# A change to a kernel

A Trainium2 kernel in raw Bass. Each change is traced through the code before it is run; then its result is given, and at the end why.

## The inputs

From the reference program:

~~~python
D_MODEL = 1024
BATCH = 1
SEQ = 1024
DEPTH = 2
CHUNK = 64
N_META = 16
S5_WIDTH = D_MODEL // 2
S5_GROUP = 16
S5_GROUPS = S5_WIDTH // S5_GROUP
S5_STATE = 64
S5_DT_MIN = 1e-3
S5_DT_MAX = 1e-1
DA_HEADS = 4
DA_HEAD_DIM = 64
DA_WIDTH = DA_HEADS * 2 * DA_HEAD_DIM
Q_BLOCK = 128
D_RNN = 1280
LRU_BLOCKS = 10
LRU_BLOCK_W = D_RNN // LRU_BLOCKS
CONV_WIDTH = 4
LRU_C = 8.0
N_GROUPS = 4
EXPERTS_PER_GROUP = 8
N_EXPERTS = N_GROUPS * EXPERTS_PER_GROUP
TOP_K_FINE = 2
D_EXPERT = 512
EXPERT_BLOCK = 128
ALPHA = (2 * DEPTH) ** 0.25
BETA = (8 * DEPTH) ** -0.25
LN_EPS = 1e-5
NEG_INF = -1e30
kernel_name = "hybrid_s5_diffattn_rglru_hmoe_block"
F32 = jnp.float32
~~~

## The kernel

This version passes the check below. Parts that the changes do not touch are left out, as marked.

~~~python
from contextlib import ExitStack
import numpy as np
import concourse.bass as bass
from concourse import mybir
P = 128
F32 = mybir.dt.float32
I32 = mybir.dt.int32
U32 = mybir.dt.uint32
ALU = mybir.AluOpType
ACT = mybir.ActivationFunctionType
AX_X = mybir.AxisListType.X
ds = bass.ds
D = 1024
KD = D // P
N_META = 16
SEQ = 1024
T = N_META + SEQ
TILES = [(0, N_META)] + [(N_META + P * i, P) for i in range(SEQ // P)]
NT = len(TILES)
DEPTH = 2
ALPHA = (2 * DEPTH) ** 0.25
LN_EPS = 1e-5
# ... lines 23 to 25 left out
HEADS = 4
HEAD_DIM = 64
LAM_INIT = 0.2
NEG = -1e30
LEAP = 4
STEPS = T // LEAP
# ... lines 32 to 35 left out
NE = GROUPS * PER_GROUP
# ... lines 37 to 43 left out
class Place:
    def __init__(self, nc, start):
        self.nc, self.at = nc, start
    def __call__(self, name, shape, dt=F32):
        self.at = (self.at + 31) // 32 * 32
        t = self.nc.alloc_sbuf_tensor_at(name, [P] + shape, dt, offset=self.at)
        self.at += int(np.prod(shape)) * 4
        assert self.at <= self.nc.sbuf_usable_end, (name, self.at)
        return t
class Order:
    def __init__(self, eng, sem):
        self.eng, self.sem, self.base, self.k = eng, sem, 0, 0
    def __call__(self, ins, wait=True):
# ... lines 57 to 63 left out
        self.outer, self.per = self.base + self.k, per
# ... lines 65 to 68 left out
def bc(ap, n):
    return ap.unsqueeze(2).to_broadcast([ap.shape[0], ap.shape[1], n])
# ... lines 71 to 74 left out
        def _(pool):
            pool.memset(K.ident[:], 0.0).then_inc(made, 1)
            pool.wait_ge(made, 1)
            pool.affine_select(out=K.ident[:], in_=K.ident[:], compare_op=ALU.not_equal, fill=1.0, base=0,
                               pattern=[[-1, P]], channel_multiplier=1).then_inc(made, 1)
            pool.wait_ge(made, 2)
def s5_and_projections(nc, K, A):
    yT, qT, kT, v_rows = K.yT, K.qT, K.kT, K.v_rows
# ... lines 83 to 93 left out
    at = Place(nc, K.free_loop)
    u = at("s5_u", [S5_PAIRS, STEPS])
    loop_at = at.at
    X = [[at(f"s5_x{b}{c}", [4, 2, WIN + 1]) for c in range(2)] for b in range(2)]
# ... lines 98 to 112 left out
    S = lambda n: small[n][:]
# ... lines 114 to 118 left out
    sem = lambda n: K.sem("s5_" + n)
# ... lines 120 to 125 left out
     h_ready, y_ready, y_copied, glu_ready, sig_done, out_done, tokens_ready, dve_order, pool_order) = map(sem, (
        "a_ready", "a_copied", "w_re_ready", "w_im_ready", "w_turned", "w_copied", "dd_ready", "lag_ready", "lag_copied",
        "bu_ready", "bu_used", "g_ready", "h_ready", "y_ready", "y_copied", "glu_ready", "sig_done", "out_done", "tokens_ready", "dve_order",
        "pool_order"))
# ... lines 130 to 150 left out
    by_token = lambda t: t.rearrange("p (c j) -> p j c", j=LEAP)
    with ExitStack() as ctx:
        psum = lambda n: ctx.enter_context(nc.psum_tensor(n, [P, 512], F32))
        pa, py = [psum(f"s5_pa{i}") for i in range(2)], [psum(f"s5_py{i}") for i in range(2)]
        pb_all = ctx.enter_context(nc.psum_tensor("s5_pb", [P, 4, 512], F32))
        pb = [pb_all[:, i, :] for i in range(4)]
        block = ctx.enter_context(nc.Block())
        @block.sync
        def _(sp):
            for i in range(NT):
                src = meta if i == 0 else x[P * (i - 1):P * i, :]
                sp.dma_start(rows_of(i), src).then_inc(x_loaded[i], 16)
            sp.dma_start(ring[1][:], w_in[:, :, 512:1024]).then_inc(w_loaded[1], 16)
            sp.wait_ge(a_ready, N_U)
            sp.dma_start(ring[0][:], w_in[:, :, 1024:1536]).then_inc(w_loaded[2], 16)
            sp.wait_ge(a_ready, N_U + N_QK // 2)
            sp.dma_start(ring[1][:], w_in[:, :, 1536:2048]).then_inc(w_loaded[3], 16)
            sp.wait_ge(a_ready, N_U + N_QK)
            sp.dma_start(w_glu[:, 0:4, :], A["l0_s5_w_glu"].rearrange("(k p) c -> p k c", p=P)).then_inc(w_loaded[4], 16)
# ... lines 170 to 283 left out
        def _(act):
# ... lines 285 to 297 left out
            def turn(i):
                t0, m = TILES[i]
                act.wait_ge(x_turned, i + 1)
                for h in range(2):
                    act.copy(hT[:, 4 * h:4 * h + 4, :, t0 // LEAP:(t0 + m) // LEAP],
                             pb[2 * (i % 2) + h].rearrange("p (k t) -> p k t", k=4)[:, :, 0:m].rearrange("p k (c j) -> p k j c", j=LEAP)).then_inc(hT_copied, 1)
# ... lines 304 to 318 left out
            for c in range(2):
                for two in range(2):
                    rows = slice(64 * two, 64 * two + 64)
                    src = py[c][rows, :].rearrange("p (s two h) -> p s two h", two=2, h=16)[:, :, two, :]
                    act.mul(CA[rows, :, 0, c, 16 * two:16 * two + 16], src, (1.0, -1.0)[c]).then_inc(c_ready, 1)
            for s in range(S5_PAIRS):
                act.wait_ge(a_ready, s + 1)
                act.copy(u[:, s, :], pa[s % 2][:, 0:STEPS]).then_inc(a_copied, 1)
            for q in range(4):
                for c in range(2):
                    act.wait_ge(w_turned, 2 * q + c + 1)
                    act.copy(w_lhs[:, 4 * q:4 * q + 4, c, :], py[c][:].rearrange("p (s m) -> p s m", s=4)).then_inc(w_copied, 1)
            def bu(st):
                pass
            def lags(_):
                act.wait_ge(m_cleared, 1)
                for q in range(4):
                    act.wait_ge(lag_ready, q + 1)
                    lag = py[q % 2][:].rearrange("p (s d h) -> p s d h", s=4, d=LEAP)
                    for r in range(LEAP):
                        rows = slice(32 * r, 32 * r + 32)
                        act.copy(Mt[rows, 4 * q:4 * q + 4, LEAP - 1 - r:LEAP, :], lag[rows, :, 0:r + 1, :]).then_inc(lag_copied, 1)
            def chunk(n):
                f, j = n // LEAP, n % LEAP
                act.wait_ge(a_ready, N_U + n + 1)
                if f >= HEADS:
# ... lines 345 to 351 stand in the diff
                    act.activation(by_token(yT[:, t, :])[:, jo, :], py[jo % 2][:, 0:STEPS], ACT.Gelu_apprx_tanh).then_inc(y_copied, 1)
            def v(i):
                m = TILES[i][1]
                n = N_U + N_QK + i
                if i == 0:
                    act.wait_ge(h_ready, S5_STEPS)
                act.wait_ge(a_ready, n + 1)
                act.copy(v_rows[0:m, i, :], pa[n % 2][0:m, :]).then_inc(a_copied, 1)
            def glu(j):
# ... lines 361 to 363 left out
                for f in range(4):
                    act.wait_ge(glu_ready, 4 * j + f + 1)
                    act.activation(gate[:, f, o:o + c], pb[f][:, 0:c], ACT.Sigmoid, bias=b_glu[:, f:f + 1]).then_inc(sig_done, 1)
            for name, i in schedule():
                {"bu": bu, "lags": lags, "chunk": chunk, "y": y, "v": v, "glu": glu}[name](i)
            act.wait_ge(a_copied, N_U + N_QK + NT)
        @block.vector
        def _(dve):
            do = Order(dve, dve_order)
# ... lines 373 to 432 left out
            for two in range(2):
                rows = slice(64 * two, 64 * two + 64)
# ... lines 435 to 437 left out
            def square(cur, nxt):
                do(tt(msq[:, 0, :], cur[:, 0, :], cur[:, 0, :], ALU.mult), wait=False)
                do(tt(msq[:, 1, :], cur[:, 1, :], cur[:, 1, :], ALU.mult), wait=False)
                do(tt(msq[:, 2, :], cur[:, 0, :], cur[:, 1, :], ALU.mult))
                do(tt(nxt[:, 0, :], msq[:, 0, :], msq[:, 1, :], ALU.subtract), wait=False)
                do(tt(nxt[:, 1, :], msq[:, 2, :], msq[:, 2, :], ALU.add))
# ... lines 444 to 516 left out
        def _(pool):
# ... lines 518 to 531 left out
            for two in range(2):
                rows = slice(64 * two, 64 * two + 64)
                tt(w_state[rows, 1, :, :, 16 * two:16 * two + 16], by_state(g1)[rows], by_state(g2)[rows], ALU.add).then_inc(w_im_ready, 1)
# ... lines 535 to 537 left out
            for half in range(2):
                k0 = 1 + 2 * half
                power = lambda c: Ap[:, k0:k0 + 2, c, :].rearrange("p k s -> p s k").unsqueeze(3).to_broadcast([P, S5_PAIRS, 2, 32])
                out_of = lambda c: CA[:, :, 0, c, :].unsqueeze(2).to_broadcast([P, S5_PAIRS, 2, 32])
                for c, op in ((0, ALU.add), (1, ALU.subtract)):
                    do(tt(by_power(g1), out_of(c), power(0), ALU.mult), wait=False)
                    do(tt(by_power(g2), out_of(1 - c), power(1), ALU.mult))
                    do(tt(CA[:, :, k0:k0 + 2, c, :], by_power(g1), by_power(g2), op))
            pool.sem_inc(ca_ready, 1)
            for st in range(S5_STEPS):
                b, p0 = (st // 2) % 2, 2 * (st % 2)
                G = [X[b][c][:, p0:p0 + 2, :, 0:WIN] for c in range(2)]
                cj, sj = (t[:, 2 * st:2 * st + 2, 0:WIN].unsqueeze(2).to_broadcast([P, 2, 2, WIN]) for t in (cs, sn))
                pool.wait_ge(g_ready, st + 1)
                do(tt(tg[0][:], G[1], sj, ALU.mult), wait=False)
                do(tt(tg[1][:], G[0], sj, ALU.mult))
                do(tt(G[0], G[0], cj, ALU.mult), wait=False)
                do(tt(G[1], G[1], cj, ALU.mult))
                do(tt(G[0], G[0], tg[0][:], ALU.subtract), wait=False)
# ... lines 557 to 596 stand in the diff
            with nc.allow_non_contiguous_dma(reason="small parameters"):
                for i, n in enumerate(("lq1", "lk1", "lq2", "lk2")):
                    sp.dma_start(lq[i][:], A["l0_da_" + n].rearrange("(a d) -> a d", a=1).to_broadcast([P, HEAD_DIM])).then_inc(loaded, 16)
                sp.dma_start(g[:], A["l0_da_subln_g"].rearrange("(p a) -> p a", a=1)).then_inc(loaded, 16)
            load_w_out(sp, K, 0)
        @block.gpsimd
        def _(pool):
            pool.memset(hide[:], 0.0).then_inc(hide_made, 1)
# ... lines 605 to 823 stand in the diff
class Norm:
    def __init__(self, nc, K, name, at):
        self.K, self.nc = K, nc
        self.st, self.mv, self.ve, self.sd = (at(f"{name}_{n}", [w]) for n, w in (
            ("stats", 12), ("mean_var", 2), ("var_eps", 1), ("dev", 1)))
        self.rs, self.nm = at(name + "_rec_dev", [2]), at(name + "_neg_mean", [2])
        self.gain, self.bias = at(name + "_gain", [D]), at(name + "_bias", [D])
        self.var_ready, self.dev_ready, self.scales_ready, self.xn_ready, self.gained, self.h_ready, self.params = (
            K.sem(f"{name}_{n}") for n in ("var_ready", "dev_ready", "scales_ready", "xn_ready", "gained", "h_ready", "params"))
    def load(self, sp, gain, bias):
        for t, src in ((self.gain, gain), (self.bias, bias)):
            sp.dma_start(t[:], src.rearrange("(a d) -> a d", a=1).to_broadcast([P, D])).then_inc(self.params, 16)
    def statistics(self, dve, do, i):
        m = TILES[i][1]
# ... lines 838 to 841 left out
        dve.tensor_scalar(self.ve[0:m, :], self.mv[0:m, 1:2], LN_EPS, None, ALU.add).then_inc(self.var_ready, 1)
    def scales(self, dve, do, i):
        m, b = TILES[i][1], i % 2
# ... lines 845 to 847 left out
        do(dve.reciprocal(self.rs[0:m, b:b + 1], self.sd[0:m, :]))
        dve.tensor_scalar(self.nm[0:m, b:b + 1], self.mv[0:m, 0:1], self.rs[0:m, b:b + 1], -1.0, ALU.mult, ALU.mult).then_inc(self.scales_ready, 1)
# ... lines 850 to 856 left out
        act.activation(z, z, ACT.Identity, scale=self.rs[0:m, b:b + 1], bias=self.nm[0:m, b:b + 1]).then_inc(self.xn_ready, 1)
# ... lines 858 to 875 left out
def load_w_out(sp, K, layer):
    w, loaded = K.w_out[layer], K.w_out_loaded[layer]
# ... lines 878 to 880 left out
def project_and_norm(nc, K, A, layer, slices, at, residual):
    L = f"l{layer}"
# ... lines 883 to 886 left out
    sem = lambda n: K.sem(f"{L}_out_{n}")
    w_out, w_loaded = K.w_out[layer], K.w_out_loaded[layer]
    r_loaded, res_loaded = sem("r_loaded"), [sem("res_loaded0"), sem("res_loaded1")]
    o_ready, z_done, order, turned, hT_ready, lg_ready, lg_done, stored = map(sem, (
        "o_ready", "z_done", "order", "turned", "hT_ready", "lg_ready", "lg_done", "stored"))
    with ExitStack() as ctx:
        po = [[ctx.enter_context(nc.psum_tensor(f"{L}_po{b}{h}", [P, 512], F32)) for h in range(2)] for b in range(2)]
        pt = [ctx.enter_context(nc.psum_tensor(f"{L}_pt{h}", [P, 4, P], F32)) for h in range(2)]
        pl = ctx.enter_context(nc.psum_tensor(f"{L}_pl", [P, 36], F32))
        block = ctx.enter_context(nc.Block())
# ... lines 897 to 916 left out
        def _(pe):
# ... lines 918 to 923 left out
            def turn(i):
                m = TILES[i][1]
                pe.wait_ge(norm.h_ready, i + 1)
                for k in range(KD):
                    last = pe.transpose(pt[k // 4][:, k % 4, 0:m], K.H[0:m, i, P * k:P * k + P], K.ident[0:m, 0:m])
                last.then_inc(turned, 1)
# ... lines 930 to 951 left out
        def _(act):
            for i in range(NT + 1):
                if i >= 1:
                    m = TILES[i - 1][1]
                    act.wait_ge(turned, i)
                    for h in range(2):
                        act.copy(hT[:, 4 * h:4 * h + 4, 0:m], pt[h][:, :, 0:m]).then_inc(hT_ready, 1)
                if i < NT:
                    norm.act(act, i)
# ... lines 961 to 985 left out
        def _(pool):
            for i in range(NT - 1):
                norm.add_bias(pool, i)
HALF = 64
# ... lines 990 to 993 left out
NOVER = 30
NCOL = MAIN + NOVER
MAX_HALVES = T // HALF
NO_ROW = 1.0e6
UNITS, EARLY_UNITS = 8, 6
# ... lines 999 to 1007 left out
        self.big, self.rank, self.column, self.x, self.at = big, rank, column, x, at
# ... lines 1009 to 1018 left out
    seen, last = [], {}
# ... lines 1020 to 1025 left out
        last[it.e] = n
    return items, seen, last
def expert_buffers(nc, K, layer):
    L = f"l{layer}"
    at = Place(nc, K.base)
    E = K.E = Kept(nc)
# ... lines 1032 to 1035 left out
    E.loaded = [nc.alloc_semaphore(f"{L}_unit_loaded{i}") for i in range(UNITS)]
# ... lines 1037 to 1049 left out
def route(nc, K, layer):
    L = f"l{layer}"
    expert_buffers(nc, K, layer)
    at = Place(nc, K.E.free - (UNITS - EARLY_UNITS) * KD * F * 4)
    n = lambda name, shape, dt=F32: at(f"{L}_rt_{name}", shape, dt)
    iota, slots, rev, thr, tok = n("iota", [P]), n("slots", [P]), n("rev", [8]), n("thr", [MAX_HALVES]), n("tok", [NT])
    tri, ones, valid, lower = n("tri", [P]), n("ones", [P]), n("valid", [NT]), n("lower", [1])
    cm, vm, dif, G, v4 = n("cm", [NT]), n("vm", [NT]), n("dif", [NT, 4]), n("G", [NT, 4]), n("v4", [NT, 4])
    pg, f48, sel, v8 = n("pg", [NT]), n("f48", [NT, 4, 8]), n("sel", [NT, 8]), n("v8", [NT, 8])
    top = [n("top1", [NT]), n("top2", [NT])]
# ... lines 1060 to 1066 left out
    sq = n("sq", [NE, NE])
    places = n("places", [2, NT, NE])
    qf, add = n("qf", [NT, NE]), n("add", [NT, NE])
# ... lines 1070 to 1073 left out
    ov = n("ov", [NOVER])
    ind, ind2 = (t[:].rearrange("p i j -> p (i j)")[:, 0:NOVER * NE].rearrange("p (i j) -> p i j", j=NE) for t in (Pm, sq))
    sem = lambda x: K.sem(f"{L}_rt_{x}")
    made, order, exp_in, exp_done, m_ready, cum_ready, r_ready, r_used, tab_ready, ranked = map(sem, (
# ... lines 1078 to 1080 left out
    with nc.psum_tensor(L + "_p_cum", [P, 2, 512], F32) as pc, nc.psum_tensor(L + "_p_tab", [P, 3, NCOL], F32) as ptab, nc.Block() as block:
        @block.sync
        def _(sp):
            sp.wait_ge(ranked, 1)
            for u in range(EARLY_UNITS):
                if u % 3 == 0:
                    e = rank_register(sp, K, u // 3)
                load_unit(sp, K.E, u, e, K.E.loaded[u])
        @block.gpsimd
        def _(pool):
            kw = dict(allow_small_or_imprecise_dtypes=True)
# ... lines 1092 to 1105 left out
        def _(act):
            act.wait_ge(exp_in, 1)
            act.activation(dif[:], dif[:], ACT.Exp).then_inc(exp_done, 1)
            act.wait_ge(exp_in, 2)
            act.activation(e2[:], e2[:], ACT.Exp).then_inc(exp_done, 1)
# ... lines 1111 to 1123 left out
        def _(dve):
# ... lines 1125 to 1197 left out
            by_token = lambda v: v[:].unsqueeze(1).to_broadcast([P, NT, NE])
# ... lines 1199 to 1225 left out
            for h in range(2):
                rows = slice(HALF * h, HALF * h + HALF)
# ... lines 1228 to 1244 left out
def main_experts(nc, K, layer):
    L = f"l{layer}"
    E = K.E
    at = Place(nc, E.free)
    n = lambda name, shape, dt=F32: at(f"{L}_ex_{name}", shape, dt)
    K.ex = ex = {}
# ... lines 1251 to 1263 left out
    sem = lambda x: K.sem(f"{L}_main_{x}")
    pair = lambda x: [sem(x + "0"), sem(x + "1")]
    gathered, scattered = map(pair, ("gathered", "scattered"))
    x_turned, xT_a, xT_v, g_ready, u_ready, silu_done, hid_done, h_turned, hT_ready, ya_ready, yv_ready, y_a, y_v, paced = map(sem, (
        "x_turned", "xT_a", "xT_v", "g_ready", "u_ready", "silu_done", "hid_done", "h_turned", "hT_ready", "ya_ready", "yv_ready",
        "y_a", "y_v", "paced"))
    with ExitStack() as ctx:
        psum = lambda x, s: ctx.enter_context(nc.psum_tensor(f"{L}_main_{x}", s, F32))
        pg, pu, ph = psum("pg", [P, 512]), psum("pu", [P, 512]), psum("ph", [P, 4, P])
        px, py = [psum(f"px{i}", [P, 4, P]) for i in range(2)], [psum(f"py{i}", [P, 512]) for i in range(2)]
        block = ctx.enter_context(nc.Block())
# ... lines 1275 to 1442 left out
def over_experts(nc, K, layer):
    L = f"l{layer}"
# ... lines 1445 to 1448 left out
    sem = lambda x: K.sem(f"{L}_over_{x}")
    pair = lambda x: [sem(x + "0"), sem(x + "1")]
    loaded = [pair(x) for x in ("g_loaded", "u_loaded", "d_loaded")]
    gathered, scattered = map(pair, ("gathered", "scattered"))
    x_turned, xT_a, xT_v, g_ready, u_ready, silu_done, hid_done, h_turned, hT_ready, y_ready, y_a, idx_done, paced, over_done = map(sem, (
        "x_turned", "xT_a", "xT_v", "g_ready", "u_ready", "silu_done", "hid_done", "h_turned", "hT_ready", "y_ready",
        "y_a", "idx_done", "paced", "over_done"))
    with ExitStack() as ctx:
        psum = lambda x, s: ctx.enter_context(nc.psum_tensor(f"{L}_over_{x}", s, F32))
        pg, pu, ph, py = psum("pg", [P, 256]), psum("pu", [P, 256]), psum("ph", [P, 2, P]), psum("py", [P, 512])
        px = [psum(f"px{i}", [P, 4, P]) for i in range(2)]
        block = ctx.enter_context(nc.Block())
# ... lines 1461 to 1477 left out
        def _(sp):
            def step(i, j, par):
                e = sp.value_load(K.over[0:1, ds(j, 1)], min_val=0, max_val=NE - 1)
                if not (isinstance(j, int) and j < 2):
                    sp.wait_ge(y_ready, j - 1)
                for kind in range(3):
                    load_unit(sp, E, 3 * par + kind, e, loaded[kind][par])
            each(sp, step)
# ... lines 1486 to 1534 left out
        def _(act):
            def step(i, j, par):
                act.wait_ge(x_turned, j + 1)
                act.copy(xT[par][:, 0:4, 0:HALF], px[0][:, :, 0:HALF]).then_inc(xT_a, 1)
                act.wait_ge(g_ready, j + 1)
                act.activation(sil[:, 0:256], pg[:], ACT.Silu).then_inc(silu_done, 1)
                act.wait_ge(y_ready, j + 1)
                act.wait_ge(idx_done, 3 * j + 3)
                act.mul(yb[par][:, 0:512], py[:], gc[par][:, 0:1]).then_inc(y_a, 1)
            each(act, step)
        @block.vector
        def _(dve):
            def step(i, j, par):
                dve.wait_ge(x_turned, j + 1)
                dve.tensor_copy(xT[par][:, 4:8, 0:HALF], px[1][:, :, 0:HALF]).then_inc(xT_v, 1)
                dve.wait_ge(u_ready, j + 1)
                dve.wait_ge(silu_done, j + 1)
                dve.tensor_tensor(hid[par][:, 0:256], sil[:, 0:256], pu[:], ALU.mult).then_inc(hid_done, 1)
                dve.wait_ge(h_turned, j + 1)
                dve.tensor_copy(hT[:, 0:2, :], ph[:]).then_inc(hT_ready, 1)
            each(dve, step)
def combine_and_norm(nc, K, A, layer):
    L, lastl = f"l{layer}", layer == DEPTH - 1
    at = Place(nc, K.base)
    K.hT = None if lastl else at("h2T", [KD, T])
# ... lines 1560 to 1562 left out
    sem = lambda n: K.sem(f"{L}_cb_{n}")
    y_loaded = [sem(f"y_loaded{i}") for i in range(YB)]
    y_summed, z_done, order, turned, hT_ready, stored = map(sem, ("y_summed", "z_done", "order", "turned", "hT_ready", "stored"))
    with ExitStack() as ctx:
        pt = [[ctx.enter_context(nc.psum_tensor(f"{L}_cpt{b}{h}", [P, 4, P], F32)) for h in range(2)] for b in range(2)]
        block = ctx.enter_context(nc.Block())
        @block.sync
        def _(sp):
            norm.load(sp, A[L + "_ln2_g"], A[L + "_ln2_b"])
            for i in range(1 if lastl else 0, NT):
                t0, m = TILES[i]
                sp.wait_ge(norm.h_ready, i + 1)
                out = K.out[t0 - N_META:t0 - N_META + m, :] if lastl else K.h2_dram[t0:t0 + m, :]
                sp.dma_start(out, K.H[0:m, i, :]).then_inc(stored, 16)
            sp.wait_ge(stored, 16 * (NT - 1 if lastl else NT))
# ... lines 1578 to 1606 left out
        def _(pe):
            if not lastl:
                for i in range(NT):
                    m = TILES[i][1]
                    pe.wait_ge(norm.h_ready, i + 1)
                    if i >= 2:
                        pe.wait_ge(hT_ready, 2 * (i - 1))
                    for k in range(KD):
                        last = pe.transpose(pt[i % 2][k // 4][:, k % 4, 0:m], K.H[0:m, i, P * k:P * k + P], K.ident[0:m, 0:m])
                    last.then_inc(turned, 1)
# ... lines 1617 to 1637 left out
    at = Place(nc, K.free_hT)
    K.y1T = at("y1T", [NB, T])
    K.free_y1T = at.at
# ... lines 1641 to 1650 left out
    sem = lambda n: K.sem("lru_" + n)
    loaded, w_loaded = sem("loaded"), [sem("w_loaded0"), sem("w_loaded1")]
# ... lines 1653 to 1661 left out
        pa = [ctx.enter_context(nc.psum_tensor(f"lru_pa{i}", [P, 512], F32)) for i in range(2)]
        block = ctx.enter_context(nc.Block())
# ... lines 1664 to 1704 left out
        def _(pe):
            with pe.Fori(0, NB // 2) as i:
                for par in range(2):
                    products(pe, i, 2 * i + par, par)
# ... lines 1709 to 1727 left out
        def _(act):
            for counted in (rec_copied, gelu_done, sig_done):
                act.sem_inc(counted, 1)
            act.wait_ge(z_in, 1)
            act.activation(m1[:], m1[:], ACT.Exp, scale=-1.0).then_inc(z_exp, 1)
            with act.Fori(0, NB // 2) as i:
                for par in range(2):
                    acts(act, 2 * i + par, par)
# ... lines 1736 to 1800 left out
    def sem(self, name):
        self.sems.append(self.nc.alloc_semaphore(name))
        return self.sems[-1]
# ... lines 1804 to 1807 left out
def hybrid_block_kernel(nc, A, out):
    K = Kept(nc)
    K.A = A
    K.out = out.rearrange("a b d -> (a b) d")
    scratch = lambda n, rows: nc.dram_tensor(n, [rows, D], F32, kind="Internal").ap()
    K.h1_dram, K.h2_dram, K.y_dram = scratch("h1_rows", T), scratch("h2_rows", T), scratch("expert_rows", 2 * T)
    at = Place(nc, nc.sbuf_base)
    K.ident, K.logits = at("ident", [P]), at("logits", [NT, 36])
    K.tok_idx, K.half_row, K.gates = at("tok_idx", [NCOL], U32), at("half_row", [NCOL], U32), at("gates", [NCOL])
    K.x_idx, K.big_row, K.big_gate = at("x_idx", [N_X], U32), at("big_row", [N_BIG], U32), at("big_gate", [N_BIG])
    K.rank_expert, K.over = at("rank_expert", [NE], I32), at("over", [NOVER + 1], I32)
    K.base = at.at
    H_BYTES = NT * D * 4
    K.h_at = (nc.sbuf_usable_end - H_BYTES) // 32 * 32
    K.H = nc.alloc_sbuf_tensor_at("H", [P, NT, D], F32, offset=K.h_at)
    W_BYTES = [KD * D * 4, NB * D * 4]
    K.w_out0_at, K.w_out1_at = ((K.h_at - w) // 32 * 32 for w in W_BYTES)
    K.w_out = [Place(nc, K.w_out0_at)("w_out0", [KD, D]), Place(nc, K.w_out1_at)("w_out1", [NB, D])]
    K.w_out_loaded = [nc.alloc_semaphore(f"w_out{i}_loaded") for i in range(2)]
    at = Place(nc, K.base)
    K.yT = at("yT", [4, T])
    K.free_yT = at.at
    K.qT, K.kT, K.v_rows = at("qT", [HEADS, T]), at("kT", [HEADS, T]), at("v_rows", [NT, 512])
    K.free_loop = at.at
# ... lines 1832 to 1848 left out
    K.free_hT = K.base + KD * T * 4
# ... lines 1850 to 1872 left out
~~~

## The check

Each version is built for the chip and then run in the instruction-level simulator with its race detector on. The run must end, and the outputs must be finite and agree with the reference within bounds. A version can fail by a data race, a semaphore race, a deadlock, NaN or inf, wrong values, a read of memory that it has not written, or a refusal by the build. The simulator fills memory that was never written with NaN and refuses most reads of bytes that still belong to an earlier tile.

## Change 1, to the kernel above

~~~diff
--- before.py
+++ after.py
@@ -345,7 +345,7 @@
                     act.wait_ge(bu_ready, K_NEEDS[f - HEADS])
                 if n == 0:
                     act.wait_ge(lag_ready, 4)
-                act.copy(by_token((qT if f < HEADS else kT)[:, f % HEADS, :])[:, j, :], pa[n % 2][:, 0:STEPS]).then_inc(a_copied, 1)
+                act.mul(by_token((qT if f < HEADS else kT)[:, f % HEADS, :])[:, j, :], pa[n % 2][:, 0:STEPS], -HEAD_DIM ** -0.5 if f < HEADS else 1.0).then_inc(a_copied, 1)
             def y(t):
                 for jo in range(LEAP):
                     act.wait_ge(y_ready, LEAP * t + jo + 1)
@@ -557,40 +557,39 @@
                 do(tt(G[1], G[1], tg[1][:], ALU.add))
                 pool.sem_inc(h_ready, 1)
 def attention(nc, K, A):
-    at = Place(nc, K.free_loop)
+    at, top = Place(nc, K.free_loop), Place(nc, K.h_at)
     K.daT = at("daT", [HEADS, T])
     K.free_da = at.at
-    top = Place(nc, K.h_at)
-    v_rows = K.v_rows
-    probs = [[top(f"prob{b}{c}", [T]) for c in range(2)] for b in range(2)]
-    w = at("w_rows", [T])
-    tail_sb = at("scores_tail_sb", [2, N_META])
-    mx2, l2 = at("row_max2", [2]), at("row_sum2", [2, 2])
-    wT = at("w_cols", [NT, P])
+    PROBS, LAG = 3, 2
+    probs = [[at(f"prob{b}{c}", [T]) for c in range(2)] for b in range(PROBS)]
+    w = [top(f"w_rows{i}", [T]) for i in range(2)]
+    wT = [at(f"w_cols{i}", [NT, P]) for i in range(2)]
+    tail_sb, mx2 = at("scores_tail_sb", [2, N_META]), at("row_min2", [2])
+    l2 = at("row_sum2", [2, 2])
+    mn, l, r, nl = at("row_min", [4]), at("row_sum", [PROBS, 2]), at("row_rec", [4, 2]), at("row_nl", [2])
     hide, ones = at("hide", [P]), at("ones64", [64])
     lq = [at(f"lq{i}", [HEAD_DIM]) for i in range(4)]
-    ldot, lexp, nlam = at("ldot", [2]), at("lexp", [2]), at("nlam", [1])
-    prod = at("lprod", [HEAD_DIM])
-    mx, nb, r, nl = at("row_max", [2]), at("row_bias", [2]), at("row_rec", [2]), at("row_nl", [1])
-    sums = [at(f"row_sum{b}", [2]) for b in range(2)]
+    ldot, lexp, nlam, prod = at("ldot", [2]), at("lexp", [2]), at("nlam", [1]), at("lprod", [HEAD_DIM])
+    sq, ss, rs, g = at("o_sq", [2, P]), at("o_ss", [NT, HEADS]), at("o_rs", [NT, HEADS]), at("subln", [1])
     assert at.at <= K.w_out0_at
-    o_sb, sq = top("o_rows", [NT, 512]), top("o_sq", [2 * P])
-    ss, rs, g = top("o_ss", [NT * HEADS]), top("o_rs", [NT * HEADS]), top("subln", [1])
-    scale = HEAD_DIM ** -0.5
+    o_sb = top("o_rows", [NT, 512])
     sem = lambda n: K.sem("da_" + n)
-    (loaded, hide_made, lam_ready, s_ready, nb_ready, exp_done, w_ready, tp_ready, tp_copied, o_ready, o_copied,
-     dve_order, lexp_done, tp_clear, met, tail_done) = map(sem, (
-        "loaded", "hide_made", "lam_ready", "s_ready", "nb_ready", "exp_done", "w_ready", "tp_ready",
-        "tp_copied", "o_ready", "o_copied", "dve_order", "lexp_done", "tp_clear", "met", "tail_done"))
-    GRP = [i // 4 + 1 for i in range(NT)]
-    TPH = sum(GRP)
-    WIDE = 1024
-    tp_at = lambda qi: sum(GRP[:qi])
+    (loaded, hide_made, lam_ready, lexp_done, s_ready, mn_ready, exp_done, w_ready, turned, turned_a, turned_v, o_ready, o_copied,
+     squared, dve_order, tail_done) = map(sem, (
+        "loaded", "hide_made", "lam_ready", "lexp_done", "s_ready", "mn_ready", "exp_done", "w_ready", "turned", "turned_a",
+        "turned_v", "o_ready", "o_copied", "squared", "dve_order", "tail_done"))
+    ms_ready, sd_ready, on_ready, oT_ready, oT_copied, g_ready = map(sem, ("ms_ready", "sd_ready", "on_ready", "oT_ready", "oT_copied", "g_ready"))
+    WIDE, PER = 1024, 4
+    units = [(hd, qi) for hd in range(HEADS - 1) for qi in range(NT)] + [(HEADS - 1, qi) for qi in reversed(range(NT))]
+    U = len(units)
+    groups = [-(-(qi + 1) // PER) for _, qi in units]
+    first_group = [sum(groups[:u]) for u in range(U + 1)]
+    tails = [sum(qi == NT - 1 for _, qi in units[:u]) for u in range(U + 1)]
     with ExitStack() as ctx:
-        S = [ctx.enter_context(nc.psum_tensor(f"scores{c}", [P, WIDE], F32)) for c in range(2)]
-        tail = ctx.enter_context(nc.psum_tensor("scores_tail", [P, 2, N_META], F32))
-        tps = [ctx.enter_context(nc.psum_tensor(f"tp{i}", [P, 4, P], F32)) for i in range(2)]
-        po = ctx.enter_context(nc.psum_tensor("po", [P, 512], F32))
+        S = [ctx.enter_context(nc.psum_tensor(f"scores{i}", [P, WIDE], F32)) for i in range(3)]
+        tp = ctx.enter_context(nc.psum_tensor("turned_w", [P, PER, P], F32))
+        out_bank = ctx.enter_context(nc.psum_tensor("weighed", [P, 512], F32))
+        po, tail = out_bank[:, 0:P], out_bank[:, P:P + 2 * N_META].rearrange("p (c n) -> p c n", c=2)
         block = ctx.enter_context(nc.Block())
         @block.sync
         def _(sp):
@@ -605,219 +604,205 @@
             pool.memset(ones[:], 1.0).then_inc(hide_made, 1)
             pool.wait_ge(hide_made, 2)
             for c in range(2):
-                pool.memset(hide[64 * c:64 * c + 1, 0:64], NEG).then_inc(hide_made, 1)
+                pool.memset(hide[64 * c:64 * c + 1, 0:64], -NEG).then_inc(hide_made, 1)
             pool.wait_ge(hide_made, 4)
-        def scores(pe, hd, par, qi):
-            q0, m = TILES[qi]
+        def cuts(u):
+            q0, m = TILES[units[u][1]]
             n = q0 + m
-            cuts = list(range(0, n, 512)) + [n]
-            def columns(c, a, b):
-                r = slice(64 * c, 64 * c + 64)
-                place = lambda a, b: S[c][0:m, a:b] if a < WIDE else tail[0:m, c, a - WIDE:b - WIDE]
-                lo = max(a, n - 64) if qi else b
-                if lo > a:
-                    last = pe.matmul(place(a, min(lo, b)), K.qT[r, hd, q0:q0 + m], K.kT[r, hd, a:min(lo, b)], start=True, stop=True)
-                if lo < b:
-                    pe.matmul(place(lo, b), K.qT[r, hd, q0:q0 + m], K.kT[r, hd, lo:b], start=True, stop=False)
-                    last = pe.matmul(place(lo, b), hide[r, 0:m], ones[r, 0:b - lo], start=False, stop=True)
-                return last
-            if n > WIDE:
-                for c in range(2):
-                    columns(c, WIDE, n).then_inc(tail_done, 1)
-                    if c == 0:
-                        pe.wait_ge(tail_done, 2 * hd + 1)
-            for c in range(2):
-                if qi == 0:
-                    pe.wait_ge(exp_done, 1 + hd * NT * 2)
-                    pe.sem_inc(met, 1)
-                else:
-                    pe.wait_ge(exp_done, 1 + (hd * NT + qi) * 2 + c - 1)
-                for a, b in zip(cuts, cuts[1:]):
-                    if a < WIDE:
-                        last = columns(c, a, b)
-                last.then_inc(s_ready, 1)
-        def turn_w(pe, hd, par, qi):
-            q0, m = TILES[qi]
-            pe.wait_ge(w_ready, 1 + hd * NT + qi + 1)
-            for gq in range(GRP[qi]):
-                pe.wait_ge(tp_copied, 1 + hd * TPH + tp_at(qi) + gq - 1)
-                tp = tps[(par * TPH + tp_at(qi) + gq) % 2]
-                if qi == 0:
-                    pe.sem_inc(met, 1)
-                for kt in range(4 * gq, min(4 * gq + 4, qi + 1)):
-                    k0, kk = TILES[kt]
-                    last = pe.transpose(tp[0:kk, kt % 4, 0:m], w[0:m, k0:k0 + kk], K.ident[0:m, 0:m])
-                last.then_inc(tp_ready, 1)
-        def weigh(pe, hd, par, qi):
-            q0, m = TILES[qi]
-            pe.wait_ge(tp_copied, 1 + hd * TPH + tp_at(qi) + GRP[qi])
-            pe.wait_ge(o_copied, 1 + hd * NT + qi)
-            if qi == 0:
-                pe.sem_inc(met, 1)
-            for kt in range(qi + 1):
-                kk = TILES[kt][1]
-                last = pe.matmul(po[0:m, 0:P], wT[0:kk, kt, 0:m], v_rows[0:kk, kt, P * hd:P * hd + P], start=kt == 0, stop=kt == qi)
-            last.then_inc(o_ready, 1)
+            ends = list(range(0, n, 512)) + [n]
+            return q0, m, n, list(zip(ends, ends[1:]))
         @block.tensor
         def _(pe):
-            pe.sem_inc(tp_ready, 1)
             pe.wait_ge(hide_made, 4)
-            pe.wait_ge(tp_clear, 2)
-            def head(hd, par):
-                for qi in range(NT):
-                    if qi == 0:
-                        scores(pe, hd, par, 0)
-                    if qi + 1 < NT:
-                        scores(pe, hd, par, qi + 1)
-                    if qi:
-                        weigh(pe, hd, par, qi - 1)
-                    turn_w(pe, hd, par, qi)
-                weigh(pe, hd, par, NT - 1)
-            for hd in range(HEADS):
-                head(hd, hd % 2)
-        def exps(act, hd, qi, c):
-            q0, m = TILES[qi]
-            n = q0 + m
-            if c == 0:
-                act.wait_ge(w_ready, 1 + hd * NT + qi - 1)
-            act.wait_ge(nb_ready, (hd * NT + qi) * 2 + c + 1)
-            prob, kw = probs[qi % 2][c], dict(bias=nb[0:m, c:c + 1], scale=scale)
-            if n <= WIDE:
-                act.activation(prob[0:m, 0:n], S[c][0:m, 0:n], ACT.Exp, accum_out=sums[qi % 2][0:m, c:c + 1], **kw).then_inc(exp_done, 1)
-            else:
-                act.activation(prob[0:m, 0:WIDE], S[c][0:m, :], ACT.Exp, accum_out=l2[0:m, c, 0:1], **kw)
-                act.activation(prob[0:m, WIDE:n], tail_sb[0:m, c, :], ACT.Exp, accum_out=l2[0:m, c, 1:2], **kw).then_inc(exp_done, 1)
-        def copies(act, hd, par, qi):
-            m = TILES[qi][1]
-            for gq in range(GRP[qi]):
-                act.wait_ge(tp_ready, 1 + hd * TPH + tp_at(qi) + gq + 1)
-                tp = tps[(par * TPH + tp_at(qi) + gq) % 2]
-                n = min(4, qi + 1 - 4 * gq)
-                act.copy(wT[:, 4 * gq:4 * gq + n, 0:m], tp[:, 0:n, 0:m]).then_inc(tp_copied, 1)
-        @block.scalar
-        def _(act):
-            act.sem_inc(tp_copied, 1)
-            act.sem_inc(exp_done, 1)
-            act.wait_ge(lam_ready, 2)
-            act.activation(lexp[:], ldot[:], ACT.Exp).then_inc(lexp_done, 1)
-            def head(hd, par):
-                for qi in range(NT):
-                    if qi == 0:
-                        exps(act, hd, 0, 0)
-                        exps(act, hd, 0, 1)
-                    if qi + 1 < NT:
-                        exps(act, hd, qi + 1, 0)
-                    copies(act, hd, par, qi)
-                    if qi + 1 < NT:
-                        exps(act, hd, qi + 1, 1)
-            for hd in range(HEADS):
-                head(hd, hd % 2)
-        def maxima(dve, do, hd, qi):
-            q0, m = TILES[qi]
-            n = q0 + m
-            for c in range(2):
-                dve.wait_ge(s_ready, (hd * NT + qi) * 2 + c + 1)
-                if n <= WIDE:
-                    do(dve.tensor_reduce(mx[0:m, c:c + 1], S[c][0:m, 0:n], AX_X, ALU.max))
-                else:
-                    if c == 0:
-                        do(dve.tensor_copy(tail_sb[0:m, :, :], tail[0:m, :, :]))
-                    do(dve.tensor_reduce(mx2[0:m, 0:1], S[c][0:m, :], AX_X, ALU.max), wait=False)
-                    do(dve.tensor_reduce(mx2[0:m, 1:2], tail_sb[0:m, c, :], AX_X, ALU.max))
-                    do(dve.tensor_reduce(mx[0:m, c:c + 1], mx2[0:m, :], AX_X, ALU.max))
-                dve.tensor_scalar(nb[0:m, c:c + 1], mx[0:m, c:c + 1], -scale, None, ALU.mult).then_inc(nb_ready, 1)
-        def combine(dve, do, hd, qi):
-            q0, m = TILES[qi]
-            n = q0 + m
-            dve.wait_ge(exp_done, 1 + (hd * NT + qi) * 2 + 2)
-            prob, l = probs[qi % 2], sums[qi % 2]
-            if n > WIDE:
-                do(dve.tensor_reduce(l[0:m, :], l2[0:m, :, :], AX_X, ALU.add))
-            do(dve.reciprocal(r[0:m, :], l[0:m, :]))
-            do(dve.tensor_tensor(nl[0:m, :], r[0:m, 1:2], nlam[0:m, :], ALU.mult))
-            do(dve.tensor_scalar(prob[1][0:m, 0:n], prob[1][0:m, 0:n], nl[0:m, 0:1], None, ALU.mult))
-            dve.wait_ge(tp_ready, 1 + hd * TPH + tp_at(qi))
-            dve.scalar_tensor_tensor(out=w[0:m, 0:n], in0=prob[0][0:m, 0:n], scalar=r[0:m, 0:1], in1=prob[1][0:m, 0:n],
-                                     op0=ALU.mult, op1=ALU.add).then_inc(w_ready, 1)
-        def out_copy(dve, hd, qi):
-            m = TILES[qi][1]
-            dve.wait_ge(o_ready, hd * NT + qi + 1)
-            dve.tensor_copy(o_sb[0:m, qi, P * hd:P * hd + P], po[0:m, 0:P]).then_inc(o_copied, 1)
-        @block.vector
-        def _(dve):
-            do = Order(dve, dve_order)
-            dve.sem_inc(w_ready, 1)
-            dve.sem_inc(o_copied, 1)
-            for tp in tps:
-                dve.memset(tp[:], 0.0).then_inc(tp_clear, 1)
-            do(dve.memset(o_sb[:, 0, :], 0.0))
-            dve.wait_ge(loaded, 80)
-            dve.tensor_tensor_reduce(prod[:], lq[0][:], lq[1][:], 1.0, 0.0, ALU.mult, ALU.add, ldot[:, 0:1]).then_inc(lam_ready, 1)
-            dve.wait_ge(lam_ready, 1)
-            dve.tensor_tensor_reduce(prod[:], lq[2][:], lq[3][:], 1.0, 0.0, ALU.mult, ALU.add, ldot[:, 1:2]).then_inc(lam_ready, 1)
-            dve.wait_ge(lexp_done, 1)
-            do(dve.tensor_tensor(nlam[:], lexp[:, 1:2], lexp[:, 0:1], ALU.subtract))
-            do(dve.tensor_scalar(nlam[:], nlam[:], -LAM_INIT, None, ALU.add))
-            def head(hd):
-                for qi in range(NT):
-                    if qi == 0:
-                        maxima(dve, do, hd, 0)
-                    combine(dve, do, hd, qi)
-                    if qi + 1 < NT:
-                        maxima(dve, do, hd, qi + 1)
-                    if qi:
-                        out_copy(dve, hd, qi - 1)
-                out_copy(dve, hd, NT - 1)
-            for hd in range(HEADS):
-                head(hd)
-            dve.wait_ge(o_copied, 1 + HEADS * NT)
-    with nc.psum_tensor("p_oT", [P, 2, 4, P], F32) as ps, nc.Block() as block:
-        ms_ready, sd_ready, on_ready, oT_ready, oT_copied, g_ready = map(sem, ("ms_ready", "sd_ready", "on_ready", "oT_ready", "oT_copied", "g_ready"))
-        order2, squared = sem("dve_order2"), sem("squared")
-        sq_a = probs[0][0]
-        BY_ACT = NT // 2
-        @block.vector
-        def _(dve):
-            do = Order(dve, order2)
-            do(dve.tensor_scalar(g[:], g[:], 1.0 - LAM_INIT, None, ALU.mult), wait=False)
-            for i in range(BY_ACT, NT):
-                for h in range(HEADS):
-                    o = o_sb[:, i, P * h:P * h + P]
-                    do(dve.tensor_tensor_reduce(sq[:, P * ((HEADS * i + h) % 2):P * ((HEADS * i + h) % 2) + P], o, o, 1.0, 0.0, ALU.mult, ALU.add, ss[:, HEADS * i + h:HEADS * i + h + 1]), wait=h == HEADS - 1 or h == 1)
-            dve.wait_ge(squared, HEADS * BY_ACT)
-            dve.tensor_scalar(ss[:], ss[:], 1.0 / P, LN_EPS, ALU.mult, ALU.add).then_inc(ms_ready, 1)
-            dve.wait_ge(sd_ready, 1)
-            do(dve.reciprocal(rs[:], rs[:]))
-            ov = o_sb[:].rearrange("p i (h e) -> p (i h) e", h=HEADS)
-            for i in range(NT):
-                v = ov[:, HEADS * i:HEADS * i + HEADS, :]
-                dve.tensor_tensor(v, v, bc(rs[:, HEADS * i:HEADS * i + HEADS], P), ALU.mult).then_inc(on_ready, 1)
-            dve.wait_ge(on_ready, NT)
-        @block.scalar
-        def _(act):
-            for n in range(HEADS * BY_ACT):
-                i, h = n // HEADS, n % HEADS
-                if n >= 2:
-                    act.wait_ge(squared, n - 1)
-                act.activation(sq_a[:, P * (n % 2):P * (n % 2) + P], o_sb[:, i, P * h:P * h + P], ACT.Square,
-                               accum_out=ss[:, n:n + 1]).then_inc(squared, 1)
-            act.wait_ge(ms_ready, 1)
-            act.activation(rs[:], ss[:], ACT.Sqrt).then_inc(sd_ready, 1)
-            act.wait_ge(order2, 1)
-            for i in range(NT):
-                q0, m = TILES[i]
-                act.wait_ge(oT_ready, i + 1)
-                act.mul(K.daT[:, :, q0:q0 + m], ps[:, i % 2, :, 0:m], g[:, 0:1]).then_inc(oT_copied, 1)
-        @block.tensor
-        def _(pe):
+            def scores(u):
+                hd, qi = units[u]
+                q0, m, n, parts = cuts(u)
+                if u:
+                    pe.wait_ge(exp_done, 2 * u - 1)
+                if n > WIDE and u > LAG + 1:
+                    pe.wait_ge(o_copied, u - LAG - 1)
+                for a, b in reversed(parts):
+                    place = lambda c, a, b: S[(2 * u + c) % 3][0:m, a:b] if b <= WIDE else tail[0:m, c, a - WIDE:b - WIDE]
+                    lo = max(a, n - 64) if qi else b
+                    rows = [slice(64 * c, 64 * c + 64) for c in range(2)]
+                    for c in range(2):
+                        last = pe.matmul(place(c, a, b), K.qT[rows[c], hd, q0:q0 + m], K.kT[rows[c], hd, a:b], start=True, stop=lo >= b)
+                        if lo >= b and a == 0:
+                            last.then_inc(s_ready, 1)
+                    if lo < b:
+                        for c in range(2):
+                            last = pe.matmul(place(c, lo, b), hide[rows[c], 0:m], ones[rows[c], 0:b - lo], start=False, stop=True)
+                            if a == 0:
+                                last.then_inc(s_ready, 1)
+            def turn(u, j):
+                hd, qi = units[u]
+                q0, m = TILES[qi]
+                n = first_group[u] + j
+                if j == 0:
+                    pe.wait_ge(w_ready, u + 1)
+                if n:
+                    pe.wait_ge((turned_a, turned_v)[(n - 1) % 2], (n - 1) // 2 + 1)
+                for kt in range(PER * j, min(PER * j + PER, qi + 1)):
+                    k0, kk = TILES[kt]
+                    last = pe.transpose(tp[0:kk, kt % PER, 0:m], w[u % 2][0:m, k0:k0 + kk], K.ident[0:m, 0:m])
+                last.then_inc(turned, 1)
+            def weigh(u, j):
+                hd, qi = units[u]
+                m = TILES[qi][1]
+                n = first_group[u] + j
+                pe.wait_ge((turned_a, turned_v)[n % 2], n // 2 + 1)
+                if j == 0 and u:
+                    pe.wait_ge(o_copied, u)
+                if j == 0 and tails[min(u + LAG + 2, U)]:
+                    pe.wait_ge(tail_done, tails[min(u + LAG + 2, U)])
+                for kt in range(PER * j, min(PER * j + PER, qi + 1)):
+                    kk = TILES[kt][1]
+                    last = pe.matmul(po[0:m, :], wT[u % 2][0:kk, kt, 0:m], K.v_rows[0:kk, kt, P * hd:P * hd + P], start=kt == 0, stop=kt == qi)
+                if j == groups[u] - 1:
+                    last.then_inc(o_ready, 1)
+            for u in range(-1, U + LAG):
+                if u + 1 < U:
+                    scores(u + 1)
+                for j in range(max(groups)):
+                    if 0 <= u - LAG + 1 < U and j < groups[u - LAG + 1]:
+                        turn(u - LAG + 1, j)
+                    if 0 <= u - LAG < U and j < groups[u - LAG]:
+                        weigh(u - LAG, j)
             for i in range(NT):
                 q0, m = TILES[i]
                 pe.wait_ge(on_ready, i + 1)
                 if i >= 2:
                     pe.wait_ge(oT_copied, i - 1)
                 for h in range(HEADS):
-                    last = pe.transpose(ps[:, i % 2, h, 0:m], o_sb[0:m, i, P * h:P * h + P], K.ident[0:m, 0:m])
+                    last = pe.transpose(S[i % 2][:, P * h:P * h + m], o_sb[0:m, i, P * h:P * h + P], K.ident[0:m, 0:m])
                 last.then_inc(oT_ready, 1)
+        def copies(eng, op, u, parity, done):
+            qi = units[u][1]
+            m = TILES[qi][1]
+            for j in range(groups[u]):
+                n = first_group[u] + j
+                if n % 2 != parity:
+                    continue
+                eng.wait_ge(turned, n + 1)
+                if u >= 2:
+                    eng.wait_ge(o_ready, u - 1)
+                k0, k1 = PER * j, min(PER * j + PER, qi + 1)
+                whole = [k for k in range(k0, k1) if TILES[k][1] == P]
+                if k0 == 0:
+                    ins = op(wT[u % 2][0:N_META, 0, 0:m], tp[0:N_META, 0, 0:m])
+                    if not whole:
+                        ins.then_inc(done, 1)
+                if whole:
+                    op(wT[u % 2][:, whole[0]:k1, 0:m], tp[:, whole[0] - k0:k1 - k0, 0:m]).then_inc(done, 1)
+        @block.scalar
+        def _(act):
+            act.wait_ge(lam_ready, 2)
+            act.activation(lexp[:], ldot[:], ACT.Exp).then_inc(lexp_done, 1)
+            def exps(u, c):
+                q0, m, n, _ = cuts(u)
+                x = 2 * u + c
+                if u >= PROBS and c == 0:
+                    act.wait_ge(w_ready, u - PROBS + 1)
+                act.wait_ge(mn_ready, x + 1)
+                s, prob, kw = S[x % 3], probs[u % PROBS][c], dict(bias=mn[0:m, x % 4:x % 4 + 1], scale=-1.0)
+                if n <= WIDE:
+                    act.activation(prob[0:m, 0:n], s[0:m, 0:n], ACT.Exp, accum_out=l[0:m, u % PROBS, c:c + 1], **kw).then_inc(exp_done, 1)
+                else:
+                    act.activation(prob[0:m, 0:WIDE], s[0:m, :], ACT.Exp, accum_out=l2[0:m, c, 0:1], **kw)
+                    act.activation(prob[0:m, WIDE:n], tail_sb[0:m, c, :], ACT.Exp, accum_out=l2[0:m, c, 1:2], **kw).then_inc(exp_done, 1)
+            def out(u):
+                hd, qi = units[u]
+                m = TILES[qi][1]
+                act.wait_ge(o_ready, u + 1)
+                act.mul(o_sb[0:m, qi, P * hd:P * hd + P], po[0:m, :], r[0:m, u % 4, 0:1]).then_inc(o_copied, 1)
+            for u in range(-1, U + LAG):
+                if u + 1 < U:
+                    exps(u + 1, 0)
+                if 0 <= u - LAG + 1 < U:
+                    copies(act, act.copy, u - LAG + 1, 0, turned_a)
+                if u + 1 < U:
+                    exps(u + 1, 1)
+                if 0 <= u - LAG < U:
+                    out(u - LAG)
+            act.wait_ge(ms_ready, 1)
+            act.activation(rs[:], ss[:], ACT.Sqrt).then_inc(sd_ready, 1)
+            act.wait_ge(g_ready, 1)
+            for i in range(NT):
+                q0, m = TILES[i]
+                act.wait_ge(oT_ready, i + 1)
+                act.mul(K.daT[:, :, q0:q0 + m], S[i % 2][:, 0:512].rearrange("p (h q) -> p h q", h=HEADS)[:, :, 0:m], g[:, 0:1]).then_inc(oT_copied, 1)
+        @block.vector
+        def _(dve):
+            do = Order(dve, dve_order)
+            do(dve.memset(ss[:], 0.0), wait=False)
+            do(dve.memset(o_sb[:, 0, :], 0.0))
+            dve.wait_ge(loaded, 80)
+            dve.tensor_tensor_reduce(prod[:], lq[0][:], lq[1][:], 1.0, 0.0, ALU.mult, ALU.add, ldot[:, 0:1]).then_inc(lam_ready, 1)
+            dve.wait_ge(lam_ready, 1)
+            dve.tensor_tensor_reduce(prod[:], lq[2][:], lq[3][:], 1.0, 0.0, ALU.mult, ALU.add, ldot[:, 1:2]).then_inc(lam_ready, 1)
+            dve.tensor_scalar(g[:], g[:], 1.0 - LAM_INIT, None, ALU.mult).then_inc(g_ready, 1)
+            dve.wait_ge(lexp_done, 1)
+            do(dve.tensor_tensor(nlam[:], lexp[:, 1:2], lexp[:, 0:1], ALU.subtract))
+            do(dve.tensor_scalar(nlam[:], nlam[:], -LAM_INIT, None, ALU.add))
+            def minimum(u, c):
+                q0, m, n, _ = cuts(u)
+                x = 2 * u + c
+                s = S[x % 3]
+                dve.wait_ge(s_ready, x + 1)
+                if x >= 4:
+                    dve.wait_ge(exp_done, x - 3)
+                if n <= WIDE:
+                    dve.tensor_reduce(mn[0:m, x % 4:x % 4 + 1], s[0:m, 0:n], AX_X, ALU.min).then_inc(mn_ready, 1)
+                else:
+                    if c == 0:
+                        dve.wait_ge(w_ready, max(u - 1, 0))
+                        dve.tensor_copy(tail_sb[0:m, :, :], tail[0:m, :, :]).then_inc(tail_done, 1)
+                        dve.wait_ge(tail_done, tails[u] + 1)
+                    do(dve.tensor_reduce(mx2[0:m, 0:1], s[0:m, :], AX_X, ALU.min), wait=False)
+                    do(dve.tensor_reduce(mx2[0:m, 1:2], tail_sb[0:m, c, :], AX_X, ALU.min))
+                    dve.tensor_reduce(mn[0:m, x % 4:x % 4 + 1], mx2[0:m, :], AX_X, ALU.min).then_inc(mn_ready, 1)
+                    dve.wait_ge(mn_ready, x + 1)
+            def combine(u):
+                q0, m, n, _ = cuts(u)
+                dve.wait_ge(exp_done, 2 * u + 2)
+                prob, lu, ru = probs[u % PROBS], l[0:m, u % PROBS, :], r[0:m, u % 4, :]
+                if n > WIDE:
+                    do(dve.tensor_reduce(lu, l2[0:m, :, :], AX_X, ALU.add))
+                if u >= 4:
+                    dve.wait_ge(o_copied, u - 3)
+                do(dve.reciprocal(ru, lu))
+                do(dve.scalar_tensor_tensor(out=nl[0:m, u % 2:u % 2 + 1], in0=lu[:, 0:1], scalar=nlam[0:m, :], in1=ru[:, 1:2], op0=ALU.mult, op1=ALU.mult))
+                if u >= 2:
+                    dve.wait_ge(turned, first_group[u - 1])
+                dve.scalar_tensor_tensor(out=w[u % 2][0:m, 0:n], in0=prob[1][0:m, 0:n], scalar=nl[0:m, u % 2:u % 2 + 1], in1=prob[0][0:m, 0:n],
+                                         op0=ALU.mult, op1=ALU.add).then_inc(w_ready, 1)
+            def square(u):
+                hd, qi = units[u]
+                m = TILES[qi][1]
+                dve.wait_ge(o_copied, u + 1)
+                if u >= 2:
+                    dve.wait_ge(squared, u - 1)
+                o = o_sb[0:m, qi, P * hd:P * hd + P]
+                dve.tensor_tensor_reduce(sq[0:m, u % 2, :], o, o, 1.0, 0.0, ALU.mult, ALU.add, ss[0:m, qi, hd:hd + 1]).then_inc(squared, 1)
+            for u in range(-1, U + LAG + 1):
+                if u + 1 < U:
+                    minimum(u + 1, 0)
+                if 0 <= u < U:
+                    combine(u)
+                if u + 1 < U:
+                    minimum(u + 1, 1)
+                if 0 <= u - LAG + 1 < U:
+                    copies(dve, dve.tensor_copy, u - LAG + 1, 1, turned_v)
+                if 0 <= u - LAG - 1 < U:
+                    square(u - LAG - 1)
+            dve.wait_ge(squared, U)
+            dve.tensor_scalar(ss[:], ss[:], 1.0 / P, LN_EPS, ALU.mult, ALU.add).then_inc(ms_ready, 1)
+            dve.wait_ge(sd_ready, 1)
+            do(dve.reciprocal(rs[:], rs[:]))
+            for i in range(NT):
+                v = o_sb[:, i, :].rearrange("p (h e) -> p h e", h=HEADS)
+                dve.tensor_tensor(v, v, bc(rs[:, i, :], P), ALU.mult).then_inc(on_ready, 1)
+            dve.wait_ge(on_ready, NT)
 def load_rows(eng, buf, source, i, sem):
     m = TILES[i][1]
     eng.dma_start(buf[0:m, :], source(i)).then_inc(sem, 16)
~~~

### Trace

1. Hunks in order.
 - The q/k copy becomes `act.mul` with factor -0.125 for q and 1.0 for k.
 - Allocations change: three `probs` pairs in `at`, two `w` in `top`, two `wT`, `mn` with 4 slots, `l` with 3, `r` with 4, `nl` with 2, and single `tail_sb`, `mx2`, `l2`.
 - PSUM becomes three two-bank `S`, one `tp`, and one `out_bank` holding both `po` and `tail`.
 - The hide value flips sign.
 - The PE, ACT and DVE programs become one pipeline over 36 `units`. The last head runs in reverse, and the normalisation moves into the same block.

2. Sign and scale. Scores become -q·k/8. The hidden entries get +1e30, `ALU.min` is the stabiliser, and Exp has scale -1 and bias min, so the result is exp(s - max). In `combine`, nl = l0·nlam/l1 and w = prob1·nl + prob0, and `out` multiplies by r0 = 1/l0. The algebra closes.

3. Space. PSUM is 6 + 1 + 1 = 8 banks. `top` needs 2·4160 + 18432 = 26752 bytes, under the 36864 of H. In `at`, the large buffers are 24960 for probs and 9216 for wT. Counted from `free_loop`, with daT 16640 and under 5 KB of small ones, they stay well short of `w_out0_at`, on the printed sizes. No refusal is seen here.

4. S rotation. x = 2u + c uses S[x%3]. `scores(u)` waits `exp_done, 2u - 1`. Unit 1 writes S[2] and S[0], and needs exp x=0, which is count 1. Unit 26 writes x=52,53 and needs exps 49,50, which is count 51, as waited. Each exp follows its minimum through `mn_ready`, so the DVE read is covered too.

5. `s_ready` position. For n=1040 the parts run reversed: (1024,1040), (512,1024), (0,512). Only a==0 increments, and it is last for each c. For n=528, part (0,512) has lo=464, so the increment sits on the hide matmul. For qi=0, lo=b and the first branch increments. Each x gets exactly one increment.

6. Turning. Group n waits for copy n-1 through the parity semaphore at (n-1)//2 + 1. n=1 waits turned_a≥1, and n=2 waits turned_v≥1. Only one group lives in `tp` at a time, so ACT and DVE do not share the bank concurrently. `wT[u%2]` is rewritten after `o_ready, u-1`, meaning unit u-2 is weighed. `w[u%2]` is rewritten after `turned, first_group[u-1]`, meaning unit u-2 is fully turned. Both close.

7. Shared `out_bank`, between engines. A tail appears at u=8, 17, 26 and 27. `scores(8)` waits `o_copied, 5`, so units 0..4 have been copied out of `po`, and the last weigh issued was unit 4. `weigh(u)` waits `tail_done, tails[u+4]`, so the tail of unit u+3 has been read before `po` is written. ACT's read of `po` and DVE's read of `tail` never overlap. The engine conflict closes.

8. Shared `out_bank`, written bits. At u=8, part (1024,1040) has lo = max(1024, 976) = 1024. PE issues four matmuls: c=0 `start=True` into tail[:,0], c=1 `start=True` into tail[:,1], hide c=0 `start=False`, hide c=1 `start=False`. The Trainium skill's PSUM page states that a first-flag matmul clears the bits of the whole 2 KiB bank in its quadrants. So c=1's start clears the bits of c=0's columns, and hide c=0 overwrites instead of adding. Rows 64..127 of tail[:,0] then hold 0 in place of -q·k/8. The removed code finished c=0's pair before starting c=1. This is a certain error in 16 key columns for 64 queries in every head. It is finite, and how far it moves the output against the bound cannot be formed from the print. In the S tensors the two c lie in different banks, so only the tail suffers.

9. Can `tail_sb` be overwritten while unit 26 still reads it? `minimum(27,0)` copies the tail again. `scores(27)` waits `o_copied, 24`, which is `out(23)`. On ACT that is issued in trip 25 after `exps(26,0)` and `exps(26,1)`. ACT is a strict FIFO, so the copy follows the readers along the chain out(23), scores(27), `s_ready`, DVE. It is safe if in-order issue is taken as in-order completion. The read of slot c=1 has no wait beyond that chain.

10. Does `l2`, also single, have such a chain? Its reader is `combine(26)`: `do(dve.tensor_reduce(lu, l2[0:m, :, :], AX_X, ALU.add))`, after `exp_done, 54`. Its next writer is `exps(27,0)`, with `accum_out=l2[0:m, c, 0:1]`. That writer waits for `w_ready, 25` (units 0..24 combined) and for `mn_ready, 55`.

11. DVE trip u=26 runs `minimum(27,0)` first, which raises `mn_ready` to 55, and only then `combine(26)`. ACT trip 26 can therefore start `exps(27,0)` while DVE has not yet reduced unit 26's `l2`. `w_ready` 27 would cover the read, but ACT does not wait for it until much later. PE adds nothing either: `scores(27)` depends on `exp_done` 53 and `o_copied` 24, neither of which follows the reduce. ACT's write of l2[:,0,:] and DVE's read of l2 are unordered. The tail activation writes l2[:,0,1:2] likewise.

12. Earlier tails, at u=8 and 17, are followed by units with n=16, which do not write `l2`, and the next writer is nine units later. The pair 26,27 exists only because `reversed(range(NT))` puts (3,8) directly after (2,8).

13. The other rings. `mn` x%4 is rewritten after `exp_done, x-3`. `l` u%3 is rewritten after `w_ready, u-2`, and `r` u%4 after `o_copied, u-3`. `sq` waits `squared, u-1`. All close.

14. Deadlock. `weigh(u)` for u=5 waits for `tail_done` 1, needing `minimum(8,0)`. The scores for 8 precede it on PE, and DVE reaches it after combine(6), then copies for unit 6 (u-LAG+1 with u=7 comes later) and square(4). `square(4)` sits in DVE trip 7 after `minimum(8,0)`, so no cycle forms. ACT's `out(5)` follows `exps(8,1)`. It advances.

15. Tail end. The final transposes write the first bank of S[i%2] after `on_ready`, which follows `squared` at U and hence all exps. `ss` is cleared first, and rows 16..127 of o_sb tile 0 are cleared too.

16. Weighing. Two faults stand. The `l2` access by ACT (unit 27) and DVE (unit 26) has no ordering on any path, so a race detector should report it during the run. The lost tail partial sum is the other. The forecast is a data race on `l2`, with wrong values as the second candidate.

Verdict before the run: it fails with a data race (chance of passing: 6 in 100).

### Result

The version failed with a data race.

~~~text
PsumBankConflict: PSUM bank conflict (core 0): PE WRITE(weighed) and the earlier PE WRITE(weighed) both use PSUM bank 7, partitions 0-31, and nothing orders them: the earlier instruction is PE instruction #1494 and engine PE is only synchronized with PE instructions through #1493. PSUM collision: two Tensor Engine matmuls from different row tiles (stationary operands at SBUF partitions 0 and 64, tiling mode 64x128) write the same PSUM bank quadrant (partitions 0-127 and 0-127) without ordering. The PE array runs different row tiles of one tiling mode concurrently; on trn2 this is NRT error 1004 (PSUM_COLLISION) at 4 or more fp32 columns per matmul and silently wrong sums at 1-2 columns.
Prior Instruction I-2816 :  PE Matmult wait:S[da_o_copied]>=5 out=[dt.float32@weighed_set+128:[[512, 128], [1, 16]]] in=[dt.float32@kT_64_set+1024:[[4160, 64], [1, 16]], dt.float32@qT_63_set+912:[[4160, 64], [1, 128]]] start_tensor_calc=True stop_tensor_calc=False tile_size=(64, 128) tile_position=(0, 0) 
Current Instruction I-2817 :  PE Matmult out=[dt.float32@weighed_set+144:[[512, 128], [1, 16]]] in=[dt.float32@kT_64_set+267264:[[4160, 64], [1, 16]], dt.float32@qT_63_set+267152:[[4160, 64], [1, 128]]] start_tensor_calc=True stop_tensor_calc=False tile_size=(64, 128) tile_position=(64, 0) 
~~~

## Trying a fix

The message names two PE matmuls into bank 7, tensor `weighed`: I-2816 at column 128 with operands at partition 0, and I-2817 at column 144 with operands at partition 64. They are the `c=0` and `c=1` score matmuls of unit 8, the first with `n > WIDE`. Each `S` slot has its own banks, but `place` puts both tails into `out_bank`, and `for c in range(2):` issues the two row tiles back to back. The removed code finished one pair and waited between them. A repair can complete the `c=0` start and hide matmuls, then wait on their semaphore before `c=1`; this also cures the cleared bits of step 8. Swapping the loops alone would leave the row tiles unordered. The unordered `l2` access of steps 10 and 11 is separate; two slots cure it.

~~~diff
--- before.py
+++ after.py
@@ -566,5 +566,5 @@
     wT = [at(f"w_cols{i}", [NT, P]) for i in range(2)]
     tail_sb, mx2 = at("scores_tail_sb", [2, N_META]), at("row_min2", [2])
-    l2 = at("row_sum2", [2, 2])
+    l2 = at("row_sum2", [2, 2, 2])
     mn, l, r, nl = at("row_min", [4]), at("row_sum", [PROBS, 2]), at("row_rec", [4, 2]), at("row_nl", [2])
     hide, ones = at("hide", [P]), at("ones64", [64])
@@ -580,4 +580,5 @@
         "turned_v", "o_ready", "o_copied", "squared", "dve_order", "tail_done"))
     ms_ready, sd_ready, on_ready, oT_ready, oT_copied, g_ready = map(sem, ("ms_ready", "sd_ready", "on_ready", "oT_ready", "oT_copied", "g_ready"))
+    tail_met = sem("tail_met")
     WIDE, PER = 1024, 4
     units = [(hd, qi) for hd in range(HEADS - 1) for qi in range(NT)] + [(HEADS - 1, qi) for qi in reversed(range(NT))]
@@ -626,13 +627,17 @@
                     lo = max(a, n - 64) if qi else b
                     rows = [slice(64 * c, 64 * c + 64) for c in range(2)]
-                    for c in range(2):
-                        last = pe.matmul(place(c, a, b), K.qT[rows[c], hd, q0:q0 + m], K.kT[rows[c], hd, a:b], start=True, stop=lo >= b)
-                        if lo >= b and a == 0:
-                            last.then_inc(s_ready, 1)
-                    if lo < b:
-                        for c in range(2):
-                            last = pe.matmul(place(c, lo, b), hide[rows[c], 0:m], ones[rows[c], 0:b - lo], start=False, stop=True)
-                            if a == 0:
+                    for cs in (((0,), (1,)) if a >= WIDE else ((0, 1),)):
+                        for c in cs:
+                            last = pe.matmul(place(c, a, b), K.qT[rows[c], hd, q0:q0 + m], K.kT[rows[c], hd, a:b], start=True, stop=lo >= b)
+                            if lo >= b and a == 0:
                                 last.then_inc(s_ready, 1)
+                        if lo < b:
+                            for c in cs:
+                                last = pe.matmul(place(c, lo, b), hide[rows[c], 0:m], ones[rows[c], 0:b - lo], start=False, stop=True)
+                                if a == 0:
+                                    last.then_inc(s_ready, 1)
+                        if cs == (0,):
+                            last.then_inc(tail_met, 1)
+                            pe.wait_ge(tail_met, tails[u] + 1)
             def turn(u, j):
                 hd, qi = units[u]
@@ -709,6 +714,6 @@
                     act.activation(prob[0:m, 0:n], s[0:m, 0:n], ACT.Exp, accum_out=l[0:m, u % PROBS, c:c + 1], **kw).then_inc(exp_done, 1)
                 else:
-                    act.activation(prob[0:m, 0:WIDE], s[0:m, :], ACT.Exp, accum_out=l2[0:m, c, 0:1], **kw)
-                    act.activation(prob[0:m, WIDE:n], tail_sb[0:m, c, :], ACT.Exp, accum_out=l2[0:m, c, 1:2], **kw).then_inc(exp_done, 1)
+                    act.activation(prob[0:m, 0:WIDE], s[0:m, :], ACT.Exp, accum_out=l2[0:m, tails[u] % 2, c, 0:1], **kw)
+                    act.activation(prob[0:m, WIDE:n], tail_sb[0:m, c, :], ACT.Exp, accum_out=l2[0:m, tails[u] % 2, c, 1:2], **kw).then_inc(exp_done, 1)
             def out(u):
                 hd, qi = units[u]
@@ -768,5 +773,5 @@
                 prob, lu, ru = probs[u % PROBS], l[0:m, u % PROBS, :], r[0:m, u % 4, :]
                 if n > WIDE:
-                    do(dve.tensor_reduce(lu, l2[0:m, :, :], AX_X, ALU.add))
+                    do(dve.tensor_reduce(lu, l2[0:m, tails[u] % 2, :, :], AX_X, ALU.add))
                 if u >= 4:
                     dve.wait_ge(o_copied, u - 3)
~~~

The `c=1` tail matmul now starts after the `c=0` pair has completed, so neither the row tiles nor the written bits meet. Units 26 and 27 take `l2` slots 0 and 1, whose former users, units 8 and 17, are covered by `w_ready`. The cost is 16 bytes and one semaphore, with `tail_met` counts 1 to 4. The wait depends on PE alone. The reuse of `tail_sb` in unit 27, through a chain of semaphores, is the main remaining risk. Chance of passing: 80 in 100.

The patched version passed the check.

The run shows that the change passes once the tail halves are ordered and `l2` has two slots; the patched version was not run on a chip. The patch cures the fault and adds no wait beyond the one between the halves. It gives up the interleaving of the two tail pairs and leaves that of the `S` parts. The `l2` slots were not tested alone, so that hunk is not proven; a wait for `w_ready` to reach 27 before `exps(27,0)` would be another way.

## Why change 1 failed

The rule stands in the message and on the Trainium skill's PSUM page: different row tiles must not write one bank and quadrant at once, and PE queue order does not keep them apart. Before the change `if c == 0: pe.wait_ge(tail_done, 2 * hd + 1)` stood between the halves.

A chip would be harmed: each of these matmuls has 16 columns, and both sources give error 1004 at 4 or more.

The trace in hindsight. The forecast was right about a data race. It came by a wrong cause: steps 10 and 11 rest it on `l2`, while the message reports PE against PE at unit 8. Step 8 listed the very matmuls but tested only written bits, and step 7 treats only different engines. Step 16 is false in "Two faults stand": the row-tile collision is a third, and it is met first.

Step 14 slips in "then copies for unit 6" and "and square(4)". Before `minimum(8,0)` DVE has done the copies of unit 5 (6-2+1) and `square(3)` (6-2-1), and the step's own next sentence puts `square(4)` after `minimum(8,0)`.

The `l2` race follows from the code, but no run reported it. The patched version removes it with `tails[u] % 2`, which is 0 for unit 26 and 1 for unit 27. The bit loss of step 8, also never reported by a run, is gone there too. Step 3's space sum rests partly on left-out sizes.

To carry over. When matmuls of one tiling mode run on different row tiles (operands at partitions 0 and 64 here), check whether their outputs share a PSUM bank and quadrant. If they do, look for a completion wait between them, because PE order alone does not suffice.
